# A change to a kernel

A Trainium2 kernel in raw Bass. Each change is traced through the code before it is run; then its result is given, and at the end why.

## The inputs

From the reference program:

~~~python
D_MODEL = 1024
BATCH = 1
SEQ = 512
DEPTH = 2
CHUNK = 64
CONV_W = 4
BR_W = 512
N_BRANCH = 3
DN_HEADS = 4
DN_DK = 128
DN_DV = 128
LRU_W = BR_W
LRU_BLOCKS = 8
LRU_BLK = LRU_W // LRU_BLOCKS
LRU_C = 8.0
LA_HEADS = 8
LA_HD = 64
LA_PAST = 8
LA_BAND = (LA_PAST + 1) * CHUNK
REL_CLIP = 128
MEM_LEN = 256
XA_HEADS = 4
XA_HD = D_MODEL // XA_HEADS
D_FF = 2816
ALPHA = (2 * DEPTH) ** 0.25
BETA = (8 * DEPTH) ** -0.25
LN_EPS = 1e-5
NORM_EPS = 1e-6
NEG_INF = -1e30
SPLITS = (DN_HEADS * DN_DK, DN_HEADS * DN_DK, DN_HEADS * DN_DV, DN_HEADS * DN_DV,
          DN_HEADS, DN_HEADS, LRU_W, LRU_W, LA_HEADS * LA_HD, LA_HEADS * LA_HD,
          LA_HEADS * LA_HD, N_BRANCH * D_MODEL)
N_IN = sum(SPLITS)
kernel_name = "hybrid_deltanet_rglru_chunkattn_deepnorm"
~~~

The reference program's inputs, by name, type and shape:

~~~text
x: float32 [1, 512, 1024]
mem: float32 [1, 256, 1024]
ln_g: float32 [2, 4, 1024]
ln_b: float32 [2, 4, 1024]
ffn_w12: float32 [2, 2, 1024, 5632]
ffn_w3: float32 [2, 2, 2816, 1024]
mix_w_in: float32 [2, 1024, 7688]
dn_conv_w: float32 [2, 4, 1536]
dn_a_log: float32 [2, 4]
dn_dt_bias: float32 [2, 4]
dn_norm_w: float32 [2, 128]
lru_conv_w: float32 [2, 4, 512]
lru_conv_b: float32 [2, 512]
lru_gate_w: float32 [2, 2, 8, 64, 64]
lru_gate_b: float32 [2, 2, 512]
lru_lambda: float32 [2, 512]
la_rel_bias: float32 [2, 8, 257]
w_branch: float32 [2, 3, 512, 1024]
mix_w_out: float32 [2, 1024, 1024]
xa_wq: float32 [2, 1024, 1024]
xa_wkv: float32 [2, 1024, 2048]
xa_wo: float32 [2, 1024, 1024]
~~~

## The kernel

This version passes the check below. Parts that the changes do not touch are left out, as marked.

~~~python
from contextlib import ExitStack
import numpy as np
import concourse.bass as bass
from concourse import mybir
F32 = mybir.dt.float32
F32R = mybir.dt.float32r
BF16 = mybir.dt.bfloat16
U16 = mybir.dt.uint16
ALU = mybir.AluOpType
ACT = mybir.ActivationFunctionType
AX = mybir.AxisListType
P = 128
DEPTH = 2
SEQ = 512
# ... lines 15 to 26 left out
HN = 4
CH = SEQ // P
# ... lines 29 to 49 left out
def mixer_tiles():
    tiles, unit = [], 0
    def add(kind, a, b, at=0, ends=True):
        nonlocal unit
        tiles.append((kind, a, b, unit, at))
# ... lines 55 to 60 left out
    def heads(h, *parts):
        for m in parts:
            add("proj", h, m)
    heads(0, 0, 1, 2, 3)
    heads(1, 3, 1)
    branches(0)
    heads(1, 0, 2)
    branches(1)
    branches(2)
    heads(2, 1, 0, 2)
    branches(3)
    heads(2, 3)
    heads(3, 1, 0, 2)
    branches(4)
    branches(5)
    heads(3, 3)
# ... lines 77 to 83 left out
    return tiles
MIXER = mixer_tiles()
MIXER_A = [sum(k[0] != "up" for k in MIXER[:t + 1]) for t in range(len(MIXER))]
MIXER_D = [sum(k[0] == "up" for k in MIXER[:t + 1]) for t in range(len(MIXER))]
INDEX = {k[:3]: t for t, k in enumerate(MIXER)}
PART = 2
FILL_LRU = 12
# ... lines 91 to 102 stand in the diff
def filled_before(h, step):
    at = DN_PE.index((h, step))
    return min(FILL_END, 4 * PARTS[0] + FILL_LRU + sum(parts_before(*x) for x in DN_PE[:at + 1]))
def parts_before(h, step):
    return FILL_AHEAD.get((h, step), FILL.get(step, 0) if (h, step) in CORE else 0)
OWNER = {"ffn_up0": "d", "ffn_down0": "d", "att_qk": "a", "att_v": "a", "lru_x": "a", "lru_g": "a", "mixer": "both",
# ... lines 109 to 168 left out
        self.sem, self.per_layer, self.start = handle, per_layer, start
    def at(self, layer, n):
        return layer * self.per_layer + (self.start + n)
class StepSignal:
    def __init__(self, handle, steps, start=0):
        self.sem, self.steps, self.next, self.start = handle, steps, 0, start
# ... lines 175 to 180 left out
    def done(self, ins, *step):
        assert self.steps[self.next % len(self.steps)] == step, (step, self.steps[self.next % len(self.steps)])
        self.next += 1
        return ins.then_inc(self.sem, 1)
class Chain:
    def __init__(self, eng, handle):
        self.eng, self.sem, self.n = eng, handle, 0
    def link(self, ins):
        self.n += 1
        ins.then_inc(self.sem, 1)
        self.eng.wait_ge(self.sem, self.n)
def delta_steps(ahead, beside, core, tail, end):
    steps = [x for s in range(LEVELS) for x in beside(s, 0, -1)] + ahead(0)
    for h in range(HN):
        steps += core(h, lambda s: beside(s, h + 1, h - 1))
        steps += tail(h, ahead(h + 1))
    return steps + end(HN - 1)
def only(h, *steps):
    return [(h, x) for x in steps] if 0 <= h < HN else []
def pe_beside(s, n, p):
    return {1: only(n, "decay_rows"), 4: only(p, "rms_cols") + (only(0, "kk") if n == 0 else []) + only(n, "norm_cols")}.get(s, [])
def pe_core(h, beside):
    steps = only(h, "v_turned", "kq", "inv0_turned")
    for s in range(1, LEVELS):
# ... lines 205 to 212 stand in the diff
            5: only(p, "z_th")}.get(s, [])
# ... lines 214 to 220 stand in the diff
            3: only(n, "silu0", "conv2") + (only(0, "decay") if n == 0 else []),
            4: only(p, "o_arg") + only(n, "k_sum", "q_sum", "k_inv", "k_rate") + only(p, "rate") + (only(n, "decay") if n else []),
            5: (only(n, "silu2") if n else []) + only(p, "z_gate"),
            6: only(p, "o_normed")}.get(s, [])
def dve_next(n):
    if n:
        return only(n, "m", "mix", "c0", "kd")
    return only(0, "m", "silu2") + only(1, "conv1") + only(0, "mix", "c0", "kd")
def dve_core(h, beside):
    steps = only(h, "t0", "y1", "c1", "qk", "x1", "vk") + (only(h + 1, "conv1") if h else [])
    for s in range(1, LEVELS):
        if s == LEVELS - 1:
            steps += beside(s) + only(h, f"n{s}", "odd", "even") + only(h - 1, "y")
        else:
            steps += only(h, f"c{s + 1}", f"n{s}", f"x{s + 1}")
# ... lines 236 to 245 stand in the diff
LRU_BESIDE_DVE = ({4 * p + 5 + n: ("conv", p, n) for p in range(KB) for n in range(4)}
                  | {4 * p + 21 + n: ("g_arg", p, n) for p in range(KB) for n in range(2)}
                  | {4 * p + 24: ("g_gate", p, 0) for p in range(KB)})
LRU_BESIDE_ACT = {4 * p + 4: ("x", p) for p in range(KB)} | {4 * p + 20: ("g_sq", p) for p in range(KB)} | {
    4 * p + 23: ("g_th", p) for p in range(KB)}
# ... lines 251 to 253 left out
LRU_ACT += [(f"q{p}",) for p in range(KB)] + [(f"y_hi{p}",) for p in range(KB)]
LRU_DVE = [(f"conv{p}",) for p in range(KB)] + [(f"{x}{p}",) for p in range(KB) for x in ("g_arg", "g_gate")]
LRU_DVE += [(f"{x}{p}",) for p in range(KB) for x in ("q", "xi")]
LRU_DVE += [(x,) for p in range(KB) for x in ([f"h{p}", f"y{p}"] + ([f"y_lo{p - 1}"] if p else []))] + [(f"y_lo{KB - 1}",)]
def trunk(nc, xT, memT, stream, par_d, ba_w_d, gate_w_d, table_d, const_d, masks_d, outT):
    with ExitStack() as ctx:
        def sem(name):
            return ctx.enter_context(nc.semaphore(name))
        def sb(name, shape, dt=F32, scope=ctx):
            return scope.enter_context(nc.sbuf_tensor(name, shape, dt))
# ... lines 264 to 274 left out
        tmp = [sb(f"tmp{n}", [P, SEQ]) for n in range(2)]
        with ExitStack() as odd_heads:
            pt_odd = sb("pt_odd", [P, CH, SEQ], F32, odd_heads)
        tmp += [sb(f"tmp{n}", [P, SEQ]) for n in range(2, 4)]
# ... lines 279 to 284 left out
        eps_0 = sb("eps_0", [P, 1])
# ... lines 286 to 291 left out
        with ExitStack() as mix:
            yc_h = sb("yc_h", [P, KB, SEQ], F32R, mix)
            yc_l = sb("yc_l", [P, KB, SEQ], F32R, mix)
            with ExitStack() as queries:
                aq = sb("aq", [P, KB, 2, SEQ], F32, queries)
            yb_h = sb("yb_h", [P, KB, SEQ], F32R, mix)
            yb_l = sb("yb_l", [P, KB, SEQ], F32R, mix)
            rows = sb("rows", [P, SEQ], F32, mix)
            cols = sb("cols", [P, 3, CH, HN], F32, mix)
            hc2 = [sb(f"hc{n}", [P, 2, CH], F32, mix) for n in range(2)]
            k_sum = sb("k_sum", [P, CH], F32, mix)
            k_rate2 = [sb(f"k_rate{n}", [P, CH], F32, mix) for n in range(2)]
            q_sum3 = [sb(f"q_sum{n}", [P, CH], F32, mix) for n in range(3)]
            v_scale2 = [sb(f"v_scale{n}", [P, CH], F32, mix) for n in range(2)]
            o_rate = sb("o_rate", [P, CH], F32, mix)
            sb("mix_fill", [P, 16], F32, mix)
            lam = sb("lam", [P, 8, KB], F32, mix)
            nea = sb("nea", [32, 2], F32, mix)
# ... lines 310 to 322 left out
            gt = sb("gt", [P, 2, SEQ], F32, mix)
            with ExitStack() as lru:
                lr = sb("lr", [P, KB, SEQ], F32, lru)
                li = sb("li", [P, KB, SEQ], F32, lru)
            with ExitStack() as dn:
                yah = sb("yah", [P, KB, SEQ], F32R, dn)
                yal = sb("yal", [P, KB, SEQ], F32R, dn)
                with ExitStack() as heads:
# ... lines 331 to 337 stand in the diff
                    dz = sb("dz", [P, 2, SEQ], F32, heads)
                    dc2 = [sb(f"dc{n}", [P, 3, SEQ], F32, heads) for n in range(2)]
                    eg = sb("eg", [P, SEQ], F32, heads)
                    state = sb("state", [P, P], F32, heads)
                    vn = sb("vn", [P, P], F32, heads)
# ... lines 343 to 359 left out
        bias = bias_back[:, :, ::-1]
        row_f = pt[0:HN, 0, :]
        probs_of = (pt, pt_odd)
        tt = tmp[3].rearrange("p (c m) -> p c m", c=CH)
# ... lines 364 to 368 left out
        n_mix, x_mix = halves(tmp[0])
        c_mix, y_mix = halves(tmp[1])
        p_mix, t_mix = halves(tmp[2])
# ... lines 372 to 413 left out
        beta_th, cols_exp = Signal(sem("beta_th"), 1), Signal(sem("cols_exp"), 1)
        dn_pe, dn_act, dn_dve = (StepSignal(sem(n), steps) for n, steps in (("dn_pe", DN_PE), ("dn_act", DN_ACT), ("dn_dve", DN_DVE)))
# ... lines 416 to 424 left out
        aux = ctx.enter_context(nc.psum_tensor("aux", [P, 4, SEQ], F32))
        B4, B5, B6, B7 = (aux[:, n, :] for n in range(4))
# ... lines 427 to 436 left out
        def tiles(bank):
            bank = bank[:, :]
            return bank.rearrange("p (c m) -> p c m", c=CH)
# ... lines 440 to 463 left out
        def _(pool):
# ... lines 465 to 468 left out
            pool.memset(eps_0[:, :], 0.0).then_inc(consts_set, 1)
# ... lines 470 to 502 left out
        def _(pe):
            def mm(out, w, x, start=True, stop=True):
                return pe.matmul(out, w, x, start=start, stop=stop, skip_group_check=True)
# ... lines 506 to 532 left out
            def simple_tile(l, name, n, ready=None, cols=slice(0, SEQ), rhs=of_x, i=0):
                free_bank(l, name, i * 4 + (n - 3))
                unit_here(l, i * 4 + (UNIT0[name] + n))
                unit(acc[:, n % 4, cols], n % SLOTS, range(KD), 0, rhs, True, True, ready).then_inc(acc_ready.sem, 1)
# ... lines 537 to 714 left out
            def attention(l):
# ... lines 716 to 719 left out
                for n in range(4):
                    unit_here(l, UNIT0["att_v"] + n)
                    for t in range(CH):
                        if n == 0:
                            free_bank(l, "att_v", t - 3)
                        for m in range(2):
                            k, c = 2 * n + m, slice(m * BRW, (m + 1) * BRW)
                            tok = slice(t * P, (t + 1) * P)
# ... lines 728 to 793 left out
            def rg_lru(l):
                pe.wait_ge(lru_dve.sem, lru_dve.after(l, f"conv{KB - 1}"))
                pe.wait_ge(mix_par_loaded[0], l * 16 + 16)
                for p in range(KB):
                    if p >= 2:
                        pe.wait_ge(lru_dve.sem, lru_dve.after(l, f"xi{p - 2}"))
                    for g in range(2):
                        mm(aux[:, 2 * (p % 2) + g, :], gate_w[:, g, p, :], lc[:, p, :]).then_inc(lru_gates.sem, 1)
# ... lines 802 to 841 left out
            def delta(l):
                def dve(h, step):
                    pe.wait_ge(dn_dve.sem, dn_dve.after(l, h, step))
                def act(h, step):
                    pe.wait_ge(dn_act.sem, dn_act.after(l, h, step))
                def filled(h, step):
                    fill(l, parts_before(h, step))
                done = dn_pe.done
                def out_spread(p):
                    for c in range(CH):
                        last = pe.transpose(tiles(B5)[:, c, :], o_rate[:, c:c + 1].broadcast_to([P, P]), ident)
                    done(last, p, "o_spread")
                def columns(x, of):
                    for c in range(CH):
                        last = mm(B5[:, x * CH + c:x * CH + c + 1], of[:, c * P:(c + 1) * P], rms_w[:, :] if x == 2 else ones[:, 0:1])
                    return last
                def squares_summed(p):
                    act(p, "o_sq")
                    done(columns(2, lr[:, p, :]), p, "rms_cols")
                def beside(s, n, p):
                    if s == 1 and n < HN:
                        if n:
                            dve(n - 1, "qk")
                        for c in range(CH):
                            last = pe.transpose(tiles(B5)[:, c, :], cols[:, 0, c, n:n + 1].broadcast_to([P, P]), ident)
                        done(last, n, "decay_rows")
                    if s == 4:
                        if n < HN:
                            if n == 0:
                                filled(n, "kk")
# ... lines 872 to 880 left out
                        if n < HN:
                            filled(n, "norm_cols")
                            act(n, "sq1")
                            columns(0, y_sum[:, :])
                            act(n, "sq0")
                            done(columns(1, sq_sum[:, :]), n, "norm_cols")
                def columns_read(n):
# ... lines 888 to 895 stand in the diff
                    done(last, n, "kk")
                def keys_turned(n):
                    filled(n, "k_turned")
                    dve(n, "m")
                    for c in range(CH):
                        last = pe.transpose(tiles(B4)[:, c, :], dc2[n % 2][:, 1, c * P:(c + 1) * P], ident)
                    done(last, n, "k_turned")
                def system_turned(n):
                    filled(n, "m_turned")
                    if n:
                        dve(n - 1, "s1")
                    for a in range(PAIRS):
                        last = pe.transpose(tiles(B7)[:, 1 + a, :], mt[:, PAIRS + a, :], ident)
# ... lines 909 to 913 left out
                for h in range(HN):
                    dc, hc = dc2[h % 2], hc2[h % 2]
                    filled(h, "v_turned")
                    if h:
                        dve(h - 1, "v3")
                    dve(h, "silu2")
                    for c in range(CH):
                        last = pe.transpose(tiles(B6)[:, c, :], dc[:, 2, c * P:(c + 1) * P], ident)
                    done(last, h, "v_turned")
                    filled(h, "kq")
                    if h:
                        act(h - 1, "o_sq")
                    else:
                        columns_read(0)
                    dve(h, "silu0")
                    for c in range(CH):
                        tok = slice(c * P, (c + 1) * P)
                        last = mm(tiles(B5)[:, c, :], dc[:, 1, tok], dc[:, 0, tok])
# ... lines 932 to 938 stand in the diff
                    done(last, h, "inv0_turned")
                    for s in range(1, LEVELS):
                        if s == LEVELS - 1 and h:
                            filled(h - 1, "o_spread")
                            if h + 1 < HN:
# ... lines 944 to 946 left out
                        filled(h, f"p{s}")
                        dve(h, f"x{s}")
                        for a in range(PAIRS):
                            last = mm(tiles(B4)[:, a, :], c_mix[:, a, :], x_mix[:, a, :])
                        done(last, h, f"p{s}")
                        beside(s, h + 1, h - 1)
                        filled(h, f"q{s}")
                        act(h, f"p{s}")
                        dve(h, f"y{s}")
                        for a in range(PAIRS):
                            last = mm(tiles(B7)[:, a, :], y_mix[:, a, :], p_mix[:, a, :])
                        done(last, h, f"q{s}")
                        filled(h, f"turn{s}")
                        if s == 1:
                            dve(h, "vk")
                        dve(h, f"n{s}")
# ... lines 963 to 1002 stand in the diff
            def delta_end(l):
                fill(l, parts_before(HN - 1, "rms_cols"))
                pe.wait_ge(dn_act.sem, dn_act.after(l, HN - 1, "o_sq"))
                for c in range(CH):
                    last = mm(B5[:, 2 * CH + c:2 * CH + c + 1], lr[:, HN - 1, c * P:(c + 1) * P], rms_w[:, :])
# ... lines 1008 to 1010 left out
                for c in range(CH):
                    last = pe.transpose(tiles(B5)[:, c, :], o_rate[:, c:c + 1].broadcast_to([P, P]), ident)
                dn_pe.done(last, HN - 1, "o_spread")
            def merge(l):
                delta_end(l)
                fill(l, len(mixer))
                wait_apart(pe, dn_dve.sem, dn_dve.after(l, HN - 1, "y_lo"))
# ... lines 1018 to 1033 left out
            def memory_keys(l):
                pe.wait_ge(mem_lo.sem, mem_lo.at(l, 1))
                for n in range(KD):
                    simple_tile(l, "mem_k", n, cols=slice(0, MEM), rhs=lambda k: (meh[:, k, :], mel[:, k, :]))
            def memory_values(l, k):
                unit_here(l, UNIT0["mem_v"] + k)
                for t in range(4):
                    if k == 0:
                        free_bank(l, "mem_v", t - 3)
                    tok = slice((t // 2) * P, (t // 2 + 1) * P)
# ... lines 1044 to 1150 left out
        def _(act):
            chain = Chain(act, act_step)
            def fn(out, in_, func, **kw):
                return act.activation(out, in_, func, **kw)
            def tile_ready(l, name, n):
                act.wait_ge(acc_ready.sem, acc_ready.at(l, TILE0[name] + 1) + n)
            def ffn_inner(l, which):
                up = f"ffn_up{which}"
                with act.Fori(0, KF // 2) as i:
                    for m in range(2):
                        tile_ready(l, up, i * 4 + 2 * m)
                        act.wait_ge(freed_d.sem, freed_d.at(l, FREE_D[up] + 2 * m) + i * 4)
                        fn(tmp[0][:, :], acc[:, 2 * m, :], ACT.Tanh, scale=0.5).then_inc(silu_th.sem, 1)
                        act.wait_ge(freed_d.sem, freed_d.at(l, FREE_D[up] + 2 * m + 2) + i * 4)
                        fn(hh[:, i * 2 + m, :], tmp[2][:, :], ACT.Copy).then_inc(inner_hi.sem, 1)
# ... lines 1166 to 1181 left out
            def layer_norm(l, norm, square, loads=None):
                def root(half):
                    cs = slice(chunks(half)[0], chunks(half)[-1] + 1)
                    act.wait_ge(variance.sem, variance.after(l, norm, half))
                    deviation.done(fn(stat[:, 2, cs], stat[:, 2, cs], ACT.Sqrt, bias=eps_0[:, :]), norm, half)
                def row(d, half):
# ... lines 1188 to 1191 left out
                    if (l, norm) != (DEPTH - 1, 3):
                        x_hi.done(fn(xh[:, d, t], xf[:, d, t], ACT.Identity, scale=gain, bias=shift), norm, half, d)
                    affine.done(fn(xf[:, d, t], xf[:, d, t], ACT.Identity, scale=gain, bias=shift), norm, half, d)
                root(0)
                act.wait_ge(par_loaded, l * 16 + 16)
                for step in LN_ORDER[norm][2:]:
                    if step == "s1":
# ... lines 1199 to 1209 left out
            def attention(l):
                for n in range(2 * KB):
                    tile_ready(l, "att_qk", n)
                    if n < KB:
                        for r in (head_rows(0), head_rows(1)):
                            last = fn(aq[r, n, r.start // HDA, :], acc[r, n % 4, :], ACT.Copy, scale=HDA ** -0.5)
                    else:
                        last = fn(ak[:, n - KB, :], acc[:, n % 4, :], ACT.Copy)
                    last.then_inc(freed_a.sem, 1)
                    if n == KB - 1:
                        delta_rows(l)
                for t in range(CH):
# ... lines 1222 to 1228 stand in the diff
                    act.wait_ge(att_out.sem, att_out.at(l, h // 2))
                    fn(probs_of[h % 2][:, 0:i + 1, i * P:(i + 1) * P], tiles(aux[:, 2 + n % 2, :])[:, 0:i + 1, :],
                       ACT.Copy).then_inc(turned_out.sem, 1)
                def out_copy(pair):
                    act.wait_ge(att_out.sem, att_out.at(l, pair + 1))
                    fn(yc_h[:, pair, :], acc[:, pair % 2, :], ACT.Copy).then_inc(yc_hi.sem, 1)
                for n in range(HA * CH):
# ... lines 1236 to 1238 left out
                    fn(s, s, ACT.Exp, bias=neg_max[:, n:n + 1], accum_out=row_sum[:, n:n + 1]).then_inc(exps.sem, 1)
# ... lines 1240 to 1248 left out
            def lru_beside(l, n):
                step, p = LRU_BESIDE_ACT.get(n, (None, None))
                if step == "x":
                    tile_ready(l, "lru_x", p)
                    fn(lx[:, p, :], acc[:, 2 + p % 2, :], ACT.Copy).then_inc(freed_a.sem, 1)
                elif step == "g_sq":
# ... lines 1255 to 1257 left out
                    lru_act.done(fn(tmp[0][:, :], acc[:, 2 + p % 2, :], ACT.Square), f"g_sq{p}")
                    fn(lg[:, p, :], acc[:, 2 + p % 2, :], ACT.Copy).then_inc(freed_a.sem, 1)
                elif step == "g_th":
                    act.wait_ge(lru_dve.sem, lru_dve.after(l, f"g_arg{p}"))
                    lru_act.done(fn(tmp[1][:, :], tmp[0][:, :], ACT.Tanh, scale=GELU_IN), f"g_th{p}")
            def rg_lru(l):
                def dve(step):
                    act.wait_ge(lru_dve.sem, lru_dve.after(l, step))
# ... lines 1266 to 1283 left out
                for p in range(KB):
                    dve(f"q{p}")
                    done(fn(lr[:, p, :], lr[:, p, :], ACT.Sqrt, scale=0.25, bias=eps_0[:, :]), f"q{p}")
                mixer_tile(l, 2)
                mixer_tile(l, 3)
                for p in range(KB):
# ... lines 1290 to 1292 left out
                    done(fn(yb_h[:, p, :], tmp[p % 2][:, :], ACT.Copy), f"y_hi{p}")
            def delta_rows(l):
                act.wait_ge(row_arg.sem, row_arg.at(l, 1))
                fn(tmp[1][0:HN, :], tmp[0][0:HN, :], ACT.Exp, scale=-1.0)
                fn(nea[0:HN, 0:1], par[0:HN, P_ALOG:P_ALOG + 1], ACT.Exp).then_inc(row_exp.sem, 1)
                fn(rows[32:32 + HN, :], B7[32:32 + HN, :], ACT.Tanh, scale=0.5).then_inc(beta_th.sem, 1)
                act.wait_ge(lam_arg.sem, lam_arg.at(l, 1))
                fn(lam[:, 2, :], lam[:, 1, :], ACT.Exp, scale=-1.0).then_inc(lam_exp.sem, 1)
            def mixer_tile(l, t):
                kind, a, b = MIXER[t][:3]
                tile_ready(l, "mixer", t)
                if kind == "proj":
# ... lines 1305 to 1308 left out
                    fn(dx[:, b, :] if b < 3 else dz[:, a % 2, :], acc[:, t % 4, :], ACT.Copy).then_inc(freed_a.sem, 1)
# ... lines 1310 to 1318 left out
                fn(gt[:, slot, :], acc[:, t % 4, :], ACT.Tanh, scale=0.5).then_inc(freed_a.sem, 1)
            drained = [KB]
            def drain(l, count):
                while drained[0] < len(MIXER) and PARTS_TO[drained[0]] <= count:
                    if MIXER[drained[0]][0] != "up":
# ... lines 1324 to 1330 stand in the diff
                    drain(l, filled_before(h, step))
                    act.wait_ge(dn_pe.sem, dn_pe.after(l, h, step))
                done = dn_act.done
                def value_scale(n):
                    drain(l, filled_before(n, "norm_cols"))
                    dve(n, "k_sum")
                    done(fn(v_scale2[n % 2][:, :], k_sum[:, :], ACT.Sqrt, scale=0.25, bias=eps_0[:, :]), n, "v_scale")
                def out_root(p):
                    drain(l, filled_before(p, "rms_cols"))
                    dve(p, "o_arg")
                    done(fn(o_rate[:, :], o_rate[:, :], ACT.Sqrt, bias=eps_q[:, :]), p, "std")
                def values_tanh(n):
                    dve(n, "conv2")
                    done(fn(y_sum[:, :], dc2[n % 2][:, 2, :], ACT.Tanh, scale=0.5), n, "th2")
                def z_tanh(p):
                    done(fn(lr[:, p, :], dz[:, p % 2, :], ACT.Tanh, scale=0.5), p, "z_th")
                def y_high(p):
                    dve(p, "y")
                    done(fn(yah[:, p, :], li[:, p, :], ACT.Copy), p, "y_hi")
                def beside(s, n, p):
                    dc, hc = dc2[n % 2], hc2[n % 2]
                    if s == 1 and n < HN:
                        if n:
                            dve(n - 1, "q_dec")
                        pe_(n, "decay_rows")
                        done(fn(eg[:, :], B5, ACT.Exp), n, "exp_g")
                        dve(n, "conv1")
                        done(fn(y_sum[:, :], dc[:, 1, :], ACT.Tanh, scale=0.5), n, "th1")
                    if s == 2 and n < HN:
                        dve(n, "silu1")
                        done(fn(y_sum[:, :], dc[:, 1, :], ACT.Square), n, "sq1")
                    if s == 3 and n < HN:
                        dve(n, "conv0")
                        done(fn(sq_sum[:, :], dc[:, 0, :], ACT.Tanh, scale=0.5), n, "th0")
                        dve(n, "decay_min")
                        done(fn(dt_[:, :, :], dt_[:, :, :], ACT.Exp), n, "decay_exp")
                        dve(n, "kd_arg")
                        done(fn(hc[:, 1, :], hc[:, 1, :], ACT.Exp), n, "kd_exp")
                        done(fn(hc[:, 0, :], hc[:, 0, :], ACT.Exp), n, "last_exp")
                        dve(n, "silu0")
                        done(fn(sq_sum[:, :], dc[:, 0, :], ACT.Square), n, "sq0")
                    if s == 4:
                        if n < HN:
                            value_scale(n)
                        if p >= 0:
                            out_root(p)
                        if n < HN:
# ... lines 1378 to 1392 stand in the diff
                    for s in range(1, LEVELS):
# ... lines 1394 to 1405 stand in the diff
                out_root(HN - 1)
                z_tanh(HN - 1)
                y_high(HN - 1)
            def merge(l):
                def split(d):
                    act.wait_ge(merged.sem, merged.at(l, d + 1))
                    fn(mh[:, d, :], xf[:, d, :], ACT.Copy).then_inc(merged_hi.sem, 1)
# ... lines 1413 to 1422 left out
            def memory_split(l):
                act.wait_ge(mem_loaded, l * 16 + 16)
                fn(meh[:, :, :], mraw[:, :, :], ACT.Copy).then_inc(mem_hi.sem, 1)
            def cross_attention(l):
                def query_out(name, n, d, bank):
                    tile_ready(l, name, n)
                    fn(xq[:, d, :], acc[:, bank, :], ACT.Copy, scale=(DM // HX) ** -0.5).then_inc(freed_a.sem, 1)
                def high(n):
# ... lines 1431 to 1433 left out
                    fn(wh[:, n % SLOTS, :], raw[:, n % SLOTS, :], ACT.Copy).then_inc(hi_by_act, 1)
# ... lines 1435 to 1437 left out
                for n in range(KD):
# ... lines 1439 to 1441 left out
                    fn(xk[:, n, :], acc[:, n % 4, 0:MEM], ACT.Copy).then_inc(freed_a.sem, 1)
# ... lines 1443 to 1449 left out
                def out_copy(h):
                    for m in range(2):
                        act.wait_ge(x_att_out.sem, x_att_out.at(l, 2 * h + m + 1))
                        fn(oh[:, 2 * h + m, :], acc[:, 2 + m, :], ACT.Copy).then_inc(xo_hi.sem, 1)
                for n in range(HX * CH):
# ... lines 1455 to 1463 left out
                    if n == X_VALUES_OUT:
                        for t in range(4):
                            tile_ready(l, "mem_v", t)
                            fn(xv[:, t // 2, (t % 2) * SEQ:(t % 2 + 1) * SEQ], acc[:, t, :], ACT.Copy).then_inc(freed_a.sem, 1)
# ... lines 1468 to 1478 left out
            for half in range(2):
                for k in range(KD):
# ... lines 1481 to 1484 left out
                    fn(xh[:, k, tokens(half)], xf[:, k, tokens(half)], ACT.Copy).then_inc(x_hi.sem, 1)
# ... lines 1486 to 1511 left out
        def _(dve):
            chain = Chain(dve, dve_step)
            link = chain.link
            tt_, ts_, stt_ = dve.tensor_tensor, dve.tensor_scalar, dve.scalar_tensor_tensor
# ... lines 1516 to 1519 left out
            def ffn_inner(l, which):
                up = f"ffn_up{which}"
                with dve.Fori(0, KF // 2) as i:
                    for m in range(2):
                        j = i * 2 + m
                        dve.wait_ge(silu_th.sem, silu_th.at(l, which * KF + 1) + j)
                        stt_(tmp[1][:, :], tmp[0][:, :], 1.0, acc[:, 2 * m, :], ALU.add, ALU.mult).then_inc(freed_d.sem, 1)
                        dve.wait_ge(freed_d.sem, freed_d.at(l, FREE_D[up] + 2 * m + 1) + i * 4)
                        tile_ready(l, up, i * 4 + (2 * m + 1))
                        tt_(tmp[2][:, :], tmp[1][:, :], acc[:, 2 * m + 1, :], ALU.mult).then_inc(freed_d.sem, 1)
                        dve.wait_ge(inner_hi.sem, inner_hi.at(l, which * KF + 1) + j)
                        low(hl[:, j, :], tmp[2][:, :], hh[:, j, :]).then_inc(inner_lo.sem, 1)
# ... lines 1532 to 1622 left out
            def attention(l):
# ... lines 1624 to 1636 left out
                for n in range(HA * CH):
# ... lines 1638 to 1646 left out
                    tt_(sc[:, i, near], bank[:, near], bias[:, h, (0 if i else P):2 * P], ALU.add).then_inc(biased.sem, 1)
# ... lines 1648 to 1702 left out
            def rg_lru(l):
                def act_(step):
                    dve.wait_ge(lru_act.sem, lru_act.after(l, step))
# ... lines 1706 to 1729 left out
            def delta_rows(l):
# ... lines 1731 to 1735 left out
                tt_(tmp[0][r, :], tmp[0][r, :], row_f, ALU.max).then_inc(row_arg.sem, 1)
# ... lines 1737 to 1740 left out
                for c in range(CH):
                    tok = slice(c * P, (c + 1) * P)
# ... lines 1743 to 1749 left out
                dve.tensor_copy(cols[:, 0, :, :], tiles(B6)[:, :, 0:HN]).then_inc(cols_ready.sem, 1)
            drained = [KB]
            def mixer_tile(l, t):
# ... lines 1753 to 1758 left out
                if r == 1:
                    stt_(xf[:, d, :], gate, 1.0, acc[:, t % 4, :], ALU.add, ALU.mult).then_inc(freed_d.sem, 1)
                    return
                stt_(gate, gate, 1.0, acc[:, t % 4, :], ALU.add, ALU.mult).then_inc(freed_d.sem, 1)
# ... lines 1763 to 1781 left out
            def delta(l):
                def act_(h, step):
                    dve.wait_ge(dn_act.sem, dn_act.after(l, h, step))
                def pe_(h, step):
                    drain(l, filled_before(h, step))
                    dve.wait_ge(dn_pe.sem, dn_pe.after(l, h, step))
# ... lines 1788 to 1831 left out
                def beside(s, n, p):
                    dc, hc = dc2[n % 2], hc2[n % 2]
                    if s == 1 and n < HN:
                        silu_of(n, 1)
                    if s == 2 and n < HN:
# ... lines 1837 to 1840 left out
                        for c in range(CH):
                            last = ts_(dt_[:, c, :], tiles(B5)[:, c, :], cols[:, 0, c, n:n + 1], 0.0, ALU.subtract, ALU.min)
                        done(last, n, "decay_min")
                        own(n, "g_last")
                        done(tt_(hc[:, 1, :].rearrange("p (c a) -> p c a", a=1), hc[:, 0, :].rearrange("p (c a) -> p c a", a=1),
                                 cols[:, 0, :, n:n + 1], ALU.subtract), n, "kd_arg")
# ... lines 1847 to 1868 left out
                def keys_decayed(n):
                    own(n, "decay")
                    own(n, "k_rate")
                    pe_(n, "kk")
                    for c in range(CH):
                        last = stt_(mt[:, c, :], tiles(B4)[:, c, :], k_rate2[n % 2][:, c:c + 1], dt_[:, c, :], ALU.mult, ALU.mult)
                    done(last, n, "m")
                def systems_mixed(n):
                    pe_(n, "m_turned")
                    done(tt_(mt[:, 0:PAIRS, :], mt[:, 0:PAIRS, :], tiles(B7)[:, 1:1 + PAIRS, :], ALU.add), n, "mix")
                def level_0(n):
# ... lines 1880 to 1889 stand in the diff
                silu_of(0, 2)
                head_conv(l, 1, 1)
                systems_mixed(0)
                level_0(0)
                keys_last(0)
                for h in range(HN):
                    dc, hc = dc2[h % 2], hc2[h % 2]
# ... lines 1897 to 1901 left out
                    pe_(h, "kq")
                    done(tt_(qk[:, :, :], tiles(B5), dt_[:, :, :], ALU.mult), h, "qk")
                    act_(h, "inv0")
                    done(tt_(x_mix, n_mix, which_mask(1), ALU.mult), h, "x1")
                    act_(h, "v_scale")
                    pe_(h, "v_turned")
                    scale = v_scale2[h % 2].rearrange("p (c a) -> p c a", a=1).broadcast_to([P, CH, P])
                    done(tt_(vk[:, :, :], tiles(B6), scale, ALU.mult), h, "vk")
                    if h and h + 1 < HN:
                        head_conv(l, h + 1, 1)
                    for s in range(1, LEVELS):
                        if s < LEVELS - 1:
                            pe_(h, f"p{s}")
# ... lines 1915 to 1917 left out
                        pe_(h, f"q{s}")
                        done(tt_(n_mix, n_mix, tiles(B7)[:, 0:PAIRS, :], ALU.subtract), h, f"n{s}")
                        own(h, f"n{s}")
                        turned = tiles(B6)[:, 0:PAIRS, :]
                        if s < LEVELS - 1:
                            done(tt_(x_mix, n_mix, which_mask(s + 1), ALU.mult), h, f"x{s + 1}")
                            if s == 1:
                                done(tt_(dc[:, 0, :], dc[:, 0, :], eg[:, :], ALU.mult), h, "q_dec")
                            pe_(h, f"turn{s}")
# ... lines 1927 to 1929 left out
                            beside(s, h + 1, h - 1)
                        else:
                            done(tt_(tt[:, PAIRS:CH, :], n_mix, wide_pair(causal), ALU.mult), h, "odd")
                            pe_(h, f"turn{s}")
                            done(tt_(tt[:, 0:PAIRS, :], turned, wide_pair(causal), ALU.mult), h, "even")
# ... lines 1935 to 1940 stand in the diff
                            break
                        pe_(h, f"s{c}")
                        if c == 0:
                            done(dve.tensor_copy(state[:, :], B7[:, 0:P]), h, "s0")
                        else:
                            act_(h, "last_exp")
                            done(stt_(state[:, :], state[:, :], hc[:, 0, c:c + 1], B7[:, 0:P], ALU.mult, ALU.add), h, f"s{c}")
# ... lines 1948 to 1971 left out
            def cross_attention(l):
                def normalise(n):
                    dve.wait_ge(x_exps.sem, x_exps.at(l, n + 1))
                    link(dve.reciprocal(x_inv[:, n:n + 1], x_sum[:, n:n + 1]))
# ... lines 1976 to 2050 left out
        for kind, a, b, _, at in MIXER:
# ... lines 2052 to 2091 left out
def kernel(**inputs):
# ... lines 2093 to 2096 left out
    ins = {n: nc.dram_tensor(n, a.shape, mybir.dt.from_np(a.dtype), kind="ExternalInput").ap() for n, a in arrays.items()}
# ... lines 2098 to 2102 left out
~~~

## The check

Each version is built for the chip and then run in the instruction-level simulator with its race detector on. The run must end, and the outputs must be finite and agree with the reference within bounds. A version can fail by a data race, a semaphore race, a deadlock, NaN or inf, wrong values, a read of memory that it has not written, or a refusal by the build. The simulator fills memory that was never written with NaN and refuses most reads of bytes that still belong to an earlier tile.

## Change 1, to the kernel above

~~~diff
--- before.py
+++ after.py
@@ -91,12 +91,13 @@
 LRU_DRAIN = {0: 20, 1: 24, 3: 28}
 FILL_AHEAD = {(0, "kk"): 4, (0, "norm_cols"): 3, (0, "k_turned"): 3, (0, "m_turned"): 2, (0, "v_turned"): 2,
               (HN - 1, "rms_cols"): 2, (HN - 1, "o_spread"): 2}
-FILL = {"kq": 1, "inv0_turned": 1, "w": 1}
+FILL = {"kq": 1, "inv0_turned": 1}
 FILL |= {f"{x}{s}": 1 for x in ("p", "q", "turn") for s in range(1, LEVELS)}
 FILL_AHEAD |= {(n, "kk"): 1 for n in range(1, HN)} | {(n - 1, "v0"): 0 for n in range(1, HN)}
 FILL_AHEAD |= {(n - 1, "o_spread"): 1 for n in range(1, HN)} | {(n, f"p{LEVELS - 1}"): 0 for n in range(1, HN)}
 FILL_AHEAD |= {(n, "norm_cols"): 1 for n in range(1, HN)} | {(n - 1, "q4"): 0 for n in range(1, HN)}
-FILL |= {f"{x}{c}": 1 for x in "vo" for c in range(CH)}
+FILL_AHEAD |= {(n, "k_turned"): 1 for n in range(1, HN)}
+FILL |= {f"v{c}": 1 for c in range(CH)} | {f"s{c}": 1 for c in range(CH - 1)} | {f"o{CH - 1}": 1}
 PARTS = [(KB if k[0] == "up" else KD) // PART for k in MIXER]
 PARTS_TO = [sum(PARTS[:t + 1]) for t in range(len(MIXER))]
 FILL_END = PARTS_TO[INDEX["gate", 0, 1]]
@@ -205,8 +206,8 @@
         steps += (only(h - 1, "o_spread") if s == LEVELS - 1 else []) + only(h, f"p{s}") + beside(s) + only(h, f"q{s}", f"turn{s}")
     return steps
 def pe_tail(h, ahead):
-    return (only(h, "w") + ahead[:1] + only(h, "v0", "o0", "s0", "v1", "o1", "s1") + ahead[1:]
-            + only(h, "v2", "o2", "s2", "v3", "o3"))
+    return (ahead[:1] + only(h, "v0", "s0", "o0", "r1", "v1", "s1", "o1") + ahead[1:]
+            + only(h, "r2", "v2", "s2", "o2", "r3", "v3", "o3"))
 def act_beside(s, n, p):
     return {1: only(n, "exp_g", "th1"), 2: only(n, "sq1"), 3: only(n, "th0", "decay_exp", "kd_exp", "last_exp", "sq0"),
             4: only(n, "v_scale") + only(p, "std") + only(n, "th2"),
@@ -214,7 +215,7 @@
 def act_core(h, beside):
     return only(h, "inv0") + [x for s in range(1, LEVELS) for x in only(h, f"p{s}") + beside(s)]
 def act_tail(h, ahead):
-    return only(h, "w") + only(h - 1, "y_hi") + ahead + only(h, "o", "o_sq")
+    return only(h - 1, "y_hi") + ahead + only(h, "o", "o_sq")
 def dve_beside(s, n, p):
     return {1: only(n, "silu1"),
             2: (only(n, "conv0") if n else []) + only(n, "g_last", "decay_min", "kd_arg"),
@@ -236,10 +237,10 @@
             steps += (only(h, "q_dec", "y2") if s == 1 else only(h, f"y{s + 1}")) + beside(s)
     return steps
 def dve_tail(h, ahead):
-    return (only(h, "v0", "s0") + ahead[:1] + only(h - 1, "y_lo") + only(h, "v1", "s1") + ahead[1:2] + only(h, "v2", "s2")
-            + ahead[2:] + only(h, "v3"))
+    return (only(h, "v0", "s0") + ahead[:1] + only(h - 1, "y_lo") + only(h, "r1", "v1", "s1") + ahead[1:2]
+            + only(h, "r2", "v2", "s2") + ahead[2:] + only(h, "r3", "v3"))
 DN_PE = delta_steps(lambda n: (only(n, "kk") if n else []) + only(n, "k_turned", "m_turned"), pe_beside, pe_core, pe_tail, lambda p: only(p, "rms_cols", "o_spread"))
-DN_ACT = delta_steps(lambda n: only(n, "kg"), act_beside, act_core, act_tail, lambda p: only(p, "std", "z_th", "y_hi"))
+DN_ACT = delta_steps(lambda n: [], act_beside, act_core, act_tail, lambda p: only(p, "std", "z_th", "y_hi"))
 DN_DVE = only(0, "conv1", "conv0") + delta_steps(dve_next, dve_beside, dve_core, dve_tail,
                      lambda p: only(p, "o_arg", "rate", "z_gate", "o_normed", "y", "y_lo"))
 CORE = {x for h in range(HN) for x in pe_core(h, lambda s: []) + pe_tail(h, [])}
@@ -331,7 +332,7 @@
                     dt_ = sb("decay", [P, CH, P], F32, heads)
                     mt = sb("mt", [P, CH, P], F32, heads)
                     qk = sb("qk", [P, CH, P], F32, heads)
-                    kg = sb("kg", [P, CH, P], F32, heads)
+                    sb("head_fill", [P, CH, P], F32, heads)
                     kd = sb("kd", [P, CH, P], F32, heads)
                     vk = sb("vk", [P, CH, P], F32, heads)
                     dx = sb("dx", [P, 3, SEQ], F32, heads)
@@ -888,8 +889,6 @@
                     dve(n, "q_sum")
                 def keys_by_keys(n):
                     k = dc2[n % 2][:, 1, :]
-                    if n:
-                        act(n - 1, "w")
                     for c in range(CH):
                         tok = slice(c * P, (c + 1) * P)
                         last = mm(tiles(B4)[:, c, :], k[:, tok], k[:, tok])
@@ -932,7 +931,6 @@
                     done(last, h, "kq")
                     filled(h, "inv0_turned")
                     dve(h, "t0")
-                    act(h, "kg")
                     dve(h, "kd")
                     for a in range(PAIRS):
                         last = pe.transpose(tiles(B4)[:, a, :], t_mix[:, a, :], ident)
@@ -963,40 +961,35 @@
                         for a in range(PAIRS):
                             last = pe.transpose(tiles(B6)[:, a, :], n_mix[:, a, :], ident)
                         done(last, h, f"turn{s}")
-                    filled(h, "w")
-                    dve(h, "even")
-                    for c in range(CH):
-                        last = mm(tiles(B4)[:, c, :], kg[:, c, :], tt[:, c, :])
-                    done(last, h, "w")
                     if h + 1 < HN:
                         filled(h + 1, "kk")
                         dve(h + 1, "silu1")
                         keys_by_keys(h + 1)
                     for c in range(CH):
-                        filled(h, f"v{c}")
+                        tok = slice(c * P, (c + 1) * P)
                         if c:
                             dve(h, f"s{c - 1}")
+                            done(mm(B6[:, P:2 * P], dc[:, 1, tok], state[:, :]), h, f"r{c}")
+                        filled(h, f"v{c}")
+                        dve(h, f"r{c}" if c else "even")
+                        done(mm(B6[:, 0:P], tt[:, c, :], vk[:, c, :]), h, f"v{c}")
+                        if c < CH - 1:
+                            filled(h, f"s{c}")
+                            dve(h, f"v{c}")
+                            if c == 2 and h + 1 < HN:
+                                dve(h + 1, "mix")
+                            done(mm(B7[:, 0:P], kd[:, c, :], vn[:, :]), h, f"s{c}")
                         else:
-                            act(h, "w")
-                        o = B6[:, 0:P]
-                        last = mm(o, tt[:, c, :], vk[:, c, :], True, c == 0)
-                        if c:
-                            last = mm(o, tiles(tmp[2])[:, c, :], state[:, :], False, True)
-                        done(last, h, f"v{c}")
-                        filled(h, f"o{c}")
+                            filled(h, f"o{c}")
+                            dve(h, f"v{c}")
                         if c == 0 and h:
                             dve(h - 1, "o_normed")
                         elif c == 0:
                             columns_read(1)
-                        dve(h, f"v{c}")
                         o = tiles(B5)[:, c, :]
                         if c:
-                            mm(o, state[:, :], dc[:, 0, c * P:(c + 1) * P], True, False)
+                            mm(o, state[:, :], dc[:, 0, tok], True, False)
                         done(mm(o, vn[:, :], qk[:, c, :], c == 0, True), h, f"o{c}")
-                        if c == 2 and h + 1 < HN:
-                            dve(h + 1, "mix")
-                        if c < CH - 1:
-                            done(mm(B7[:, 0:P], kd[:, c, :], vn[:, :]), h, f"s{c}")
                         if c == 1 and h + 1 < HN:
                             keys_turned(h + 1)
                             system_turned(h + 1)
@@ -1222,7 +1215,8 @@
                     tile_ready(l, "att_v", t)
                     fn(av[:, t, :], acc[:, t, :], ACT.Copy).then_inc(freed_a.sem, 1)
                 act.wait_ge(cols_ready.sem, cols_ready.at(l, 1))
-                fn(cols[:, 2, :, :], cols[:, 0, :, :], ACT.Exp).then_inc(cols_exp.sem, 1)
+                chain.link(fn(cols[:, 2, :, :], cols[:, 0, :, :], ACT.Exp))
+                fn(cols[:, 2, :, :], cols[:, 2, :, :], ACT.Copy, scale=-1.0).then_inc(cols_exp.sem, 1)
                 def turned_copy(n):
                     h, i = divmod(n, CH)
                     act.wait_ge(turned.sem, turned.at(l, n + 1))
@@ -1324,7 +1318,6 @@
                         mixer_tile(l, drained[0])
                     drained[0] += 1
             def delta(l):
-                act.wait_ge(cols_exp.sem, cols_exp.at(l, 1))
                 def dve(h, step):
                     act.wait_ge(dn_dve.sem, dn_dve.after(l, h, step))
                 def pe_(h, step):
@@ -1378,15 +1371,8 @@
                             values_tanh(n)
                     if s == 5 and p >= 0:
                         z_tanh(p)
-                def keys_out(n):
-                    pe_(n, "k_turned")
-                    for c in range(CH):
-                        last = fn(kg[:, c, :], tiles(B4)[:, c, :], ACT.Identity, scale=cols[:, 2, c, n:n + 1],
-                                  bias=eps_0[:, :])
-                    done(last, n, "kg")
                 for s in range(LEVELS):
                     beside(s, 0, -1)
-                keys_out(0)
                 for h in range(HN):
                     pe_(h, "inv0_turned")
                     done(fn(n_mix, tiles(B4)[:, 0:PAIRS, :], ACT.Copy), h, "inv0")
@@ -1394,12 +1380,8 @@
                         pe_(h, f"p{s}")
                         done(fn(p_mix, tiles(B4)[:, 0:PAIRS, :], ACT.Copy), h, f"p{s}")
                         beside(s, h + 1, h - 1)
-                    pe_(h, "w")
-                    done(fn(tmp[2][:, :], B4, ACT.Copy, scale=-1.0), h, "w")
                     if h:
                         y_high(h - 1)
-                    if h + 1 < HN:
-                        keys_out(h + 1)
                     pe_(h, f"o{CH - 1}")
                     done(fn(li[:, h, :], B5, ACT.Copy), h, "o")
                     done(fn(lr[:, h, :], B5, ACT.Square), h, "o_sq")
@@ -1880,10 +1862,12 @@
                     own(n, "mix")
                     done(tt_(c_mix, mt[:, 0:PAIRS, :], level_mask(0), ALU.mult), n, "c0")
                 def keys_last(n):
-                    act_(n, "kg")
+                    pe_(n, "k_turned")
+                    act_(n, "kd_exp")
                     for c in range(CH):
                         last = ts_(kd[:, c, :], tiles(B4)[:, c, :], hc2[n % 2][:, 1, c:c + 1], None, ALU.mult)
                     done(last, n, "kd")
+                dve.wait_ge(cols_exp.sem, cols_exp.at(l, 1))
                 for s in range(LEVELS):
                     beside(s, 0, -1)
                 keys_decayed(0)
@@ -1935,6 +1919,9 @@
                             if h:
                                 head_gated(h - 1)
                     for c in range(CH):
+                        if c:
+                            pe_(h, f"r{c}")
+                            done(stt_(vk[:, c, :], B6[:, P:2 * P], cols[:, 2, c, h:h + 1], vk[:, c, :], ALU.mult, ALU.add), h, f"r{c}")
                         pe_(h, f"v{c}")
                         done(ts_(vn[:, :], B6[:, 0:P], k_rate2[h % 2][:, c:c + 1], None, ALU.mult), h, f"v{c}")
                         if c == CH - 1:
~~~

### Trace

1. Hunks, in order.
 - Fill tables: `w` and the `o0`..`o2` entries go; `s0`..`s2`, `o3` and `(n, "k_turned")` for n = 1..3 get 1.
 - `pe_tail`: no `w`; s_c now precedes o_c; `r1`..`r3` are new.
 - `act_tail`, `dve_tail`, `DN_ACT`: `w` and `kg` dropped, `r` added on DVE.
 - SBUF: `kg` becomes the unnamed-in-code filler `head_fill`, same shape.
 - PE `keys_by_keys`: wait on ACT `w` removed (B4). `inv0_turned`: wait on `kg` removed.
 - PE tail: the B4 `w` matmuls go; r_c goes into `B6[:, P:2 * P]`, v_c into `B6[:, 0:P]`, s_c into `B7[:, 0:P]`, o_c into B5, in that order.
 - ACT attention: `cols[:, 2]` is exponentiated, linked, then negated; `cols_exp` is incremented by the negation.
 - ACT delta: `cols_exp` wait, `keys_out` and the `w` copy into `tmp[2]` removed.
 - DVE: `keys_last` waits for `k_turned` and `kd_exp`; a `cols_exp` wait is added at the head; r_c updates `vk[:, c, :]` in place.

2. Is the algebra the same? The old value was tt^T·vk_c + w^T·state with w = -(kg^T·tt), kg being the turned keys times exp(g) per token. The new one is tt^T·(vk_c + (-exp g)·(K·state)). r_c is `mm(B6[:, P:2 * P], dc[:, 1, tok], state)`, which gives [tok, dv] from keys [dk, tok] and state [dk, dv]. The per-token factor is `cols[:, 2, c, h:h + 1]`, a [P, 1] operand, now negative. The two expressions agree.

3. Do the step lists match the code? PE for one head, after turn5: kk of h+1; v0, s0, o0; r1, v1, s1, o1; k_turned and m_turned of h+1; r2, v2, s2, o2; r3, v3, o3. `pe_tail` gives `ahead[:1]`, then the same sequence, then `ahead[1:]` after o1. For h = 3, `ahead` is empty and the guards `h + 1 < HN` skip those parts. DVE: v0, s0, m, y_lo, r1, v1, s1, mix, r2, v2, s2, c0, kd, r3, v3. The loop adds `r{c}` only for c > 0 before v_c, so it matches. ACT has lost both `kg` and `w` in list and code. The asserts in `done` hold.

4. Do fills agree? `filled` is called for v0..v3, s0..s2 and o3, and for k_turned inside `keys_turned`. r_c and o0..o2 have count 0. Per head the count drops from 9 (`w`, four v, four o) to 8; three k_turned parts come back. The total is one lower, and `fill(l, len(mixer))` in `merge` completes the rest. The omitted drain lines are not printed, but nothing shown depends on the missing part.

5. Is B4 protected without the `w` wait? `keys_by_keys(h + 1)` overwrites B4, last read by ACT for `p5`-style copies. PE does `act(h, f"p{s}")` before each q_s, so the last p copy has completed. k_turned then waits `dve(n, "m")`, which closes the read of kk. `inv0_turned` waits `dve(h, "kd")`, which is the only remaining reader of the turned keys. Closed.

6. Is B6 safe with two halves in one bank? For c = 1, PE waits `s0` of DVE; DVE did v0 before s0 in its order and its v0 result was awaited by PE before s0's matmul, so the read of `B6[:, 0:P]` is over. PE writes r1; DVE reads it after `pe_(h, "r1")`; PE writes v1 only after `dve(h, "r1")`. No bank overlap. Both matmuls start fresh groups (start=True) and nothing accumulates afterwards. Operands are legal: DVE r_c has one PSUM tensor input and SBUF `vk`.

7. Are the keys still there for r3? They are in `dc2[h % 2][:, 1, :]`. `head_conv(l, h + 1, 1)` writes the other buffer. The head that reuses this buffer is h + 2, whose conv1 is issued by DVE in core h + 1, after DVE waited `pe_(h, "r3")`. Closed. `cols[:, 2]` is written under `cols_exp`, and DVE waits for it before all its delta work; the negation is behind `chain.link`.

8. `vn`: v1 of DVE overwrites it after waiting for PE v1. PE issued o0 (reader of `vn`) before r1 and v1, and the Trainium skill's page on TensorE says matmuls start and end in program order, so v1's increment covers o0. Closed for `vn`.

9. `state` needs the same question: what orders the read by o_c against the write by DVE s_c? There is one `state`, [P, P]. Take c = 1:
 - PE: `dve(h, "s0")`, r1, v1, `dve(h, "v1")`, then `done(mm(B7[:, 0:P], kd[:, c, :], vn[:, :]), h, f"s{c}")`, which increments `dn_pe`.
 - PE after that: `mm(o, state[:, :], dc[:, 0, tok], True, False)`, which must read the state left by s0.
 - DVE: `pe_(h, f"s{c}")`, `act_(h, "last_exp")`, then `stt_(state[:, :], state[:, :], hc[:, 0, c:c + 1], B7[:, 0:P], ...)`, which writes `state`.
 The DVE wait is satisfied by the matmul just before the o1 read. `last_exp` was finished earlier, in the previous head's beside step. `drain` inside `pe_` concerns mixer tiles filled up to s1, all issued before o1. PE has no wait between the s1 and o1 matmuls that would involve DVE. So PE's read of `state` and DVE's write of it have no ordering edge either way.

10. Could c = 0 or c = 3 hide it? At c = 0 the `state` matmul is skipped; DVE's s0 write has its previous reader, o3 of head h - 1, before it in PE order, so it is ordered. At c = 3 there is no s_3. At c = 2 the pattern of step 9 repeats: s2 signals, o2 then reads `state`, DVE rewrites it. Before the change o_c stood ahead of s_c on PE, so the in-order completion behind the s_c increment covered the read; the swap removed exactly that cover.

11. Other places. B7 for s2 waits `dve(h + 1, "mix")`, and DVE issues mix after s1 and before r2, with no need for PE s2: no cycle. `kd` of h + 1 is written after DVE waited PE s2, the last reader. `vk` r_c in place is followed by PE v_c behind `dve(h, "r{c}")`, and the older write of `vk` is long ordered through `even`. No deadlock appears in the printed lines.

12. Weighing: the algebra, step lists, banks and fills hold. The fault is the unordered write of `state` by DVE s1 and s2 against the PE reads in o1 and o2, in every head. It exists on every schedule as a missing ordering, and the race detector should report it at the first head's c = 1. Wrong values could follow on some timings, but the race is met first. The forecast is a data race.

Verdict before the run: it fails with a data race (chance of passing: 4 in 100).

### Result

The version failed with a data race.

~~~text
RaceCondition: Single-core race (core 0)
WRITE(state) without proper synchronization with prior op READ(state) which is PE instruction #2993, but this WRITE is only synchronized with PE instructions through #2992.
Prior Instruction I-3151 :  PE Matmult out=[dt.float32@aux_set+640:[[2048, 128], [1, 128]]] in=[dt.float32@dc0_set+128:[[1536, 128], [1, 128]], dt.float32@state_set:[[128, 128], [1, 128]]] start_tensor_calc=True stop_tensor_calc=False tile_size=(128, 128) tile_position=(0, 0) 
Current Instruction I-16917 : DVE TensorScalarPtr wait:S[dn_act]>=7 out=[dt.float32@state_set:[[128, 128], [1, 128]]] in=[dt.float32@state_set:[[128, 128], [1, 128]], dt.float32@hc0_set+1:[[8, 128], [1, 1]], dt.float32@aux_set+1536:[[2048, 128], [1, 128]]] op0=AluOpType.mult reverse0=False op1=AluOpType.add reverse1=False apply_transpose=False is_tensor_scalar_addr=False is_scalar_tensor_tensor=True is_tensor_tensor_scan=False negate_second_output=False  update:S[dn_dve]++1
~~~

## Trying a fix

Step 9 found it: PE #2993, reading `state_set` with `dc0_set+128`, is head 0's o1 state matmul; #2992, the last covered, is the s1 matmul. DVE I-16917 is s1's `stt_`. The state read must precede s_c's increment; step 10 names c = 2 too.

~~~diff
--- before.py
+++ after.py
@@ -974,4 +974,7 @@
                         dve(h, f"r{c}" if c else "even")
                         done(mm(B6[:, 0:P], tt[:, c, :], vk[:, c, :]), h, f"v{c}")
+                        o = tiles(B5)[:, c, :]
+                        if c:
+                            mm(o, state[:, :], dc[:, 0, tok], True, False)
                         if c < CH - 1:
                             filled(h, f"s{c}")
@@ -987,7 +990,4 @@
                         elif c == 0:
                             columns_read(1)
-                        o = tiles(B5)[:, c, :]
-                        if c:
-                            mm(o, state[:, :], dc[:, 0, tok], True, False)
                         done(mm(o, vn[:, :], qk[:, c, :], c == 0, True), h, f"o{c}")
                         if c == 1 and h + 1 < HN:
~~~

For c = 1 and 2 the state read now stands before the s_c matmul, whose in-order completion covers it; `dve(h, f"s{c - 1}")` already orders the new state before it. The open B5 group sees only matmuls into other banks before its `vn` half, so its sum stands. Step lists and counts are unchanged. The main risk is a second race or a fill limit in left-out lines. Chance of passing: 88 in 100.

The patched version passed the check.

The pass confirms that the state read ahead of s_c closes the reported race and that no second fault trips the check; the patched version was not run on a chip. The patch cures the fault at c = 1 and 2. It gives up part of the swap: s_c now stands behind one half of o_c, though still ahead of the `vn` half. That the fill matmuls keep out of B5 rests on left-out lines.

## Why change 1 failed

The deciding rule comes from the message together with the Trainium skill's page on TensorE: an increment covers only PE work up to its own matmul. Before the change both halves of o_c stood ahead of s_c, so that increment covered the `state` read. The architecture page calls unsynchronised concurrent access a real hazard, so a chip could feed o1 or o2 a partly updated state; not run.

The trace in hindsight. The forecast was right. Step 9 decided it, and step 10 rightly limits it to c = 1 and 2.

Step 3, "after turn5", is false: `6: only(p, "o_normed")` must be reached, so `LEVELS` is at least 7 and the last turn is at least turn6. The "`p5`-style copies" of step 5 slip likewise; its wait on `p{s}` still closes B4.

Step 4, "drops from 9", is false for heads 0 to 2, where `FILL_AHEAD` sets v0 to 0: 8 becomes 7. Only head 3 goes from 9 to 8. The net loss of one part stands.

Step 9, "in the previous head's beside step", is false for head 0, the reported case: the opening `beside(s, 0, -1)` loop does it.

Step 7, "before all its delta work", is too wide: `DN_DVE` opens with conv1 and conv0 of head 0, and the `cols_exp` wait stands directly before the `beside(s, 0, -1)` loop. The wait still precedes every r_c, the only reader of `cols[:, 2]` in the printed DVE delta code.

Step 4's closing of the drain rests on left-out lines. The patched version keeps the fills and the B4, B6 and `vk` changes and passes, settling those doubts for the simulator.

To carry over. When a signalling matmul is moved ahead of another on PE, list every buffer that the engine waiting on that signal overwrites, and check that each PE read of its old contents is issued no later than the signalling matmul, or that another wait orders the overwrite after that read.
